# A change to a kernel

A Trainium2 kernel in Tile. Each change is traced through the code before it is run; then its result is given, and at the end why.

## The inputs

From the reference program:

~~~python
D_MODEL = 2048
BATCH = 1
SEQ = 256
DEPTH = 1
D_RNN = 2048
RNN_BLOCKS = 16
RNN_BLOCK_W = D_RNN // RNN_BLOCKS
CONV_W = 4
LRU_C = 8.0
HEAD_DIM = 128
HEADS_PER_GROUP = 8
DILATED_GROUPS = ((128, 1), (512, 4), (2048, 16))
N_GROUPS = len(DILATED_GROUPS)
N_ATTN_HEADS = N_GROUPS * HEADS_PER_GROUP
D_QKV = N_ATTN_HEADS * HEAD_DIM
D_ATTN_OUT = HEADS_PER_GROUP * HEAD_DIM
ATTN_BLOCK = 128
ROPE_THETA = 500000.0
ROT_DIM = HEAD_DIM // 4
NORM_EPS = 1e-6
SPLIT_SIZES = (D_RNN, D_RNN, D_QKV, D_QKV, D_QKV, D_ATTN_OUT, D_MODEL, D_MODEL)
D_IN_TOTAL = 2 * D_RNN + 3 * D_QKV + D_ATTN_OUT + 2 * D_MODEL
kernel_name = "hybrid_rglru_dilated_attn_block"
_drawn_inputs = setup_inputs
def setup_inputs(seed: int = 0) -> dict:
    key = jax.random.key(seed)
    ks = jax.random.split(key, 16)
    f32 = jnp.float32
    nrm = lambda k, shape, scale: jax.random.normal(k, shape, f32) * scale
    u = jax.random.uniform(ks[8], (DEPTH, D_RNN), f32, 0.9, 0.999)
    s = u ** (1.0 / LRU_C)
    lru_lambda = jnp.log(s) - jnp.log1p(-s)
    return {
        "x": jax.random.normal(ks[0], (BATCH, SEQ, D_MODEL), f32),
        "ln_pre_g": 1.0 + nrm(ks[1], (DEPTH, D_MODEL), 0.02),
        "w_in": nrm(ks[2], (DEPTH, D_MODEL, D_IN_TOTAL), D_MODEL ** -0.5),
        "conv_w": nrm(ks[3], (DEPTH, CONV_W, D_RNN), CONV_W ** -0.5),
        "conv_b": nrm(ks[4], (DEPTH, D_RNN), 0.02),
        "w_rg": nrm(ks[5], (DEPTH, RNN_BLOCKS, RNN_BLOCK_W, RNN_BLOCK_W), RNN_BLOCK_W ** -0.5),
        "b_rg": nrm(ks[6], (DEPTH, D_RNN), 0.02),
        "w_ig": nrm(ks[7], (DEPTH, RNN_BLOCKS, RNN_BLOCK_W, RNN_BLOCK_W), RNN_BLOCK_W ** -0.5),
        "b_ig": nrm(ks[9], (DEPTH, D_RNN), 0.02),
        "lru_lambda": lru_lambda,
        "w_rnn_out": nrm(ks[10], (DEPTH, D_RNN, D_MODEL), D_RNN ** -0.5),
        "w_attn_out": nrm(ks[11], (DEPTH, D_ATTN_OUT, D_MODEL), D_ATTN_OUT ** -0.5),
        "w_o": nrm(ks[12], (DEPTH, D_MODEL, D_MODEL), D_MODEL ** -0.5),
        "ln_post_g": 1.0 + nrm(ks[13], (DEPTH, D_MODEL), 0.02),
    }
def setup_inputs(seed=0):
    import zlib
    import numpy as np
    out = dict(_drawn_inputs(seed))
    spreads = {}
    factors = {'b_rg': 8.0, 'b_ig': 8.0, 'ln_post_g': 3.925}
    for name, (base, spread) in spreads.items():
        noise = np.random.default_rng([zlib.crc32(name.encode()), seed]).standard_normal(out[name].shape)
        drawn = base * np.exp(spread * noise) if base else spread * noise
        out[name] = __import__('jax').numpy.asarray(drawn.astype(out[name].dtype))
    for name, factor in factors.items():
        out[name] = (out[name] * factor).astype(out[name].dtype)
    return out
~~~

## The kernel

This version passes the check below. Lines that stand in the diff are not repeated here, as marked.

~~~python
import math
from contextlib import ExitStack
import concourse.bass as bass
import concourse.tile as tile
from concourse import mybir
from concourse._compat import with_exitstack
F32 = mybir.dt.float32
F32R = mybir.dt.float32r
AF = mybir.ActivationFunctionType
ALU = mybir.AluOpType
AX = mybir.AxisListType
P = 128
D = 2048
S = 256
NK = D // P
GRP = 512
HD = 128
NH = 8
NG = 3
ROT = 32
EPS = 1e-6
SCALE = HD ** -0.5
OFF_RX = 0
OFF_RG = 2048
OFF_Q = 4096
OFF_K = OFF_Q + 3072
OFF_V = OFF_K + 3072
OFF_AG = OFF_V + 3072
OFF_GR = OFF_AG + 1024
OFF_GA = OFF_GR + 2048
CW, CB, BR, BI, LAM, GP = 0, 4, 5, 6, 7, 8
NPAR = 9
# ... lines 33 to 39 stand in the diff
                                          mybir.EngineType.Pool}))
    const = ctx.enter_context(tc.tile_pool(name="const", bufs=1))
    big = ctx.enter_context(tc.tile_pool(name="big", bufs=1))
    raw = ctx.enter_context(tc.tile_pool(name="raw", bufs=3))
    spl = ctx.enter_context(tc.tile_pool(name="spl", bufs=4))
# ... lines 45 to 73 stand in the diff
    def tick():
        now[0] += 1
        heavy = True
        for job in list(jobs):
            if job[0] <= now[0] and (heavy or job[2]):
                heavy = heavy and job[2]
                step(job)
    def step(job):
        try:
            d = next(job[1])
            job[2] = isinstance(d, float)
            job[0] = now[0] + int(d)
        except StopIteration:
            jobs.remove(job)
    def spawn(gen):
        job = [now[0], gen, False]
        jobs.append(job)
        step(job)
    def finish_jobs():
        while jobs:
            tick()
    ones = const.tile([P, P], F32, name="ones")
    nc.gpsimd.memset(ones, 1.0)
    first = const.tile([P, 1], F32, name="first")
    nc.scalar.activation(first, ones[:, 0:1], AF.Copy)
    warm = ps_aux.tile([P, GRP], F32, name="warm", tag="aux")
    for _ in range(WARM):
# ... lines 101 to 107 stand in the diff
            nc.sync.dma_start(par_sb, par)
# ... lines 109 to 129 stand in the diff
            c0 = g * 1024 + half * GRP
            plan += [(w_in, OFF_Q + c0, NK, f"q{g}{half}"), (w_in, OFF_K + c0, NK, f"k{g}{half}")]
        plan += [(w_in, OFF_V + g * 1024 + half * GRP, NK, f"v{g}{half}") for g in range(NG)]
        plan.append((w_in, OFF_AG + half * GRP, NK, f"ag{half}"))
    plan += [(w_in, OFF_GA + j * GRP, NK, f"ga{j}") for j in range(4)]
    for j in range(4):
        plan += [(w_in, OFF_RX + j * GRP, NK, f"rx{j}"), (w_in, OFF_RG + j * GRP, NK, f"rg{j}")]
        if j < 2:
            plan += [(w_attn_out, jj * GRP, 8, f"ao{jj}") for jj in (2 * j, 2 * j + 1)]
        elif j == 2:
            plan.append((w_in, OFF_GR, NK, "gr0"))
    plan += [(w_in, OFF_GR + j * GRP, NK, f"gr{j}") for j in range(1, 4)]
    plan += [(w_rnn_out, j * GRP, NK, f"ro{j}") for j in range(4)]
    plan += [(w_o, j * GRP, range(3), f"o{j}") for j in range(2)] + [(w_o, j * GRP, [3], f"o{j}") for j in range(2)]
    plan += [(w_o, j * GRP, NK, f"o{j}") for j in range(2, 4)]
    def raw_stream():
        first = True
        for w, col0, nk, tag in plan:
            for kq in range(nk // 4) if isinstance(nk, int) else nk:
                t = raw.tile([P, 4, GRP], F32, name=f"raw_{tag}_{kq}", tag="raw")
                n = 4 if not first else 1 if kq == 0 else 2
                xs = load_x(kq, n) if first else iter(())
                for k0 in range(0, 4, n):
                    if n > 1:
                        next(xs, None)
                    r0 = (kq * 4 + k0) * P
                    nc.sync.dma_start(t[:, k0:k0 + n, :], w[r0:r0 + n * P, col0:col0 + GRP]
                                      .rearrange("(k p) n -> p k n", p=P))
                    if n == 1:
                        next(xs)
                yield tag, kq * 4, n, t, xs
            first = False
    def weight_stream():
        raws, queue = raw_stream(), []
        while True:
            while len(queue) < 3:
                r = next(raws, None)
                if r is None:
                    break
                queue.append(r)
            if not queue:
                return
            tag, kk0, n, t, xs = queue[0]
            for k in range(0, 4, 2):
                h = spl.tile([P, 2, GRP], F32R, name=f"wh_{tag}_{kk0 + k}", tag="wh")
                l = spl.tile([P, 2, GRP], F32R, name=f"wl_{tag}_{kk0 + k}", tag="wl")
                m = min(n, 2)
                for i in range(0, 2, m):
                    if m == 2:
                        next(xs, None)
                    src = t[:, k + i:k + i + m, :]
                    nc.scalar.activation(h[:, i:i + m, :], src, AF.Copy)
                    nc.vector.tensor_tensor(l[:, i:i + m, :], src, h[:, i:i + m, :].bitcast(F32), op=ALU.subtract)
                    if m == 1:
                        next(xs)
                if k == 2:
                    queue.pop(0)
                    for r in raws:
                        queue.append(r)
                        break
                yield tag, kk0 + k, [(h[:, kk, :], l[:, kk, :]) for kk in range(2)]
    stream = weight_stream()
    ready = []
    def next_pair(tag):
        while len(ready) <= AHEAD:
            p = next(stream, None)
            if p is None:
                break
            ready.append(p)
        p = ready.pop(0)
        assert p[0] == tag
        return p[1], p[2]
    def mm_tok(acc, t, k, lh, ll, wh, wl, nk):
        ts = slice(t * P, (t + 1) * P)
        acc = acc[t] if isinstance(acc, list) else acc[:, t, :]
# ... lines 205 to 211 stand in the diff
            k0, pair = next_pair(tag)
# ... lines 213 to 256 stand in the diff
        lam = par_sb[:, LAM, :]
        e, z, z2, acc = (sp[:, i, :] for i in range(4))
        yield 3
        nc.vector.tensor_scalar(z, lam, -1.0, None, op0=ALU.mult)
        nc.vector.tensor_tensor(z, z, lam, op=ALU.max)
        nc.scalar.activation(e, z, AF.Exp, scale=-1.0)
        yield 1
        nc.vector.tensor_scalar(z, e, 2.0, None, op0=ALU.add)
        nc.vector.reciprocal(z, z)
        nc.vector.tensor_tensor(z, z, e, op=ALU.mult)
        nc.vector.tensor_tensor(z2, z, z, op=ALU.mult)
        nc.vector.tensor_scalar(acc, z2, 1.0 / 19, 1.0 / 17, op0=ALU.mult, op1=ALU.add)
        for n in (15, 13, 11, 9, 7, 5, 3, 1):
            nc.vector.tensor_tensor(acc, acc, z2, op=ALU.mult)
            nc.vector.tensor_scalar(acc, acc, 1.0 / n, None, op0=ALU.add)
            if n % 4 == 3:
                yield 2
        nc.vector.tensor_tensor(acc, acc, z, op=ALU.mult)
# ... lines 275 to 284 stand in the diff
        for i, w in enumerate((w_rg, w_ig)):
            nc.sync.dma_start(gw[:, i * 512:(i + 1) * 512].rearrange("p (n d) -> p n d", d=P),
# ... lines 287 to 303 stand in the diff
        yield 1
        xch, xcl = split(xc, f"xc{j}")
        yield 2
        rt, it = bigt(f"rt{j}"), bigt(f"it{j}")
        for c in range(4):
            if c:
                yield 1
            n = j * 4 + c
            cs = slice(c * S, (c + 1) * S)
            pg = ps_aux.tile([P, 2, S], F32, name=f"pg{n}", tag="aux")
            for i in range(2):
                ws = slice((i * 4 + c) * P, (i * 4 + c + 1) * P)
                nc.tensor.matmul(pg[:, i, :], gwh[:, ws], xch[:, cs], start=(i == 0), stop=False, skip_group_check=True)
                nc.tensor.matmul(pg[:, i, :], gwh[:, ws], xcl[:, cs], start=False, stop=False, skip_group_check=True)
# ... lines 318 to 324 stand in the diff
            if c == 2:
                yield 2
            n = j * 4 + c
# ... lines 328 to 334 stand in the diff
        nc.scalar.activation(th, th, AF.Sqrt, scale=-1.0)
        yield 2
        nc.vector.tensor_tensor(it, it, th, op=ALU.mult)
        yield 1
        h = bigt(f"h{j}")
        hsv[j] = h
        for c in range(4):
            cs = slice(c * S, (c + 1) * S)
# ... lines 343 to 363 stand in the diff
    qkv = {}
# ... lines 365 to 371 stand in the diff
            r = work.tile([P, 4, 4, 32], F32, name=f"{kind}r{g}{half}{t}", tag="rope")
            nc.scalar.activation(r.rearrange("p e h j -> p h e j"), acc[:, t, :].rearrange("p (h e j) -> p h e j", h=4, e=4),
                                 AF.Copy, scale=rstd[:, t:t + 1])
            m = work.tile([P, 2, 4, ROT], F32, name=f"{kind}m{g}{half}{t}", tag="ropem")
            rot = r[:, 0]
            cosb = trig_sb[:, t, 0, :].unsqueeze(1).to_broadcast([P, 4, ROT])
            nc.vector.tensor_tensor(m[:, 0], rot, cosb, op=ALU.mult)
            for o in range(2):
                sn = trig_sb[:, t, 1, o * hf:(o + 1) * hf].unsqueeze(1).to_broadcast([P, 4, hf])
# ... lines 381 to 394 stand in the diff
    def v_group(g, half, acc):
        v = bigt(f"v{g}{half}")
        v4 = v.rearrange("p (t h d) -> p t h d", t=2, d=HD)
        for t in range(2):
            nc.scalar.activation(v4[:, t].rearrange("p h d -> p (h d)"), acc[:, t, :], AF.Copy,
                                 scale=rstd[:, t:t + 1])
        qkv["v", g, half] = v4
    sgate = {}
    def attn_gate(half, acc):
        z = bigt(f"agz{half}")
        sg = bigt(f"ags{half}")
        z3, s3 = (a.rearrange("p (t n) -> p t n", n=GRP) for a in (z, sg))
        for t in range(2):
            nc.scalar.activation(z3[:, t], acc[:, t, :], AF.Copy, scale=rstd[:, t:t + 1])
            nc.scalar.activation(s3[:, t], acc[:, t, :], AF.Sigmoid, scale=rstd[:, t:t + 1])
        nc.vector.tensor_tensor(z, z, sg, op=ALU.mult)
        sgate[half] = z3
    prob, rden = {}, {}
    def scores(half, hh):
        h = half * 4 + hh
        while ("k", 2, half) not in qkv or ("q", 2, half) not in qkv:
            yield 1
        rden[h] = const.tile([P, 2, 4], F32, name=f"rd{h}")
        (qh, ql), (kh, kl) = qkv["q", 0, half], qkv["k", 0, half]
        exs = []
        for t in range(2):
            if t:
                yield 1
            ts = slice(t * P, (t + 1) * P)
            st = rden[h][:, t]
            ss = ps_aux.tile([P, GRP], F32, name=f"ss{h}{t}", tag="aux")
            nc.tensor.matmul(ss[:, :S], qh[:, hh, ts], kh[:, hh, :], start=True, stop=False)
            nc.tensor.matmul(ss[:, :S], qh[:, hh, ts], kl[:, hh, :], start=False, stop=False)
            nc.tensor.matmul(ss[:, :S], ql[:, hh, ts], kh[:, hh, :], start=False, stop=True)
            for g in (1, 2):
                nc.tensor.matmul(ss[:, (g + 1) * P:(g + 2) * P], qkv["q", g, half][:, hh, ts],
                                 qkv["k", g, half][:, t, :, hh, :], start=True, stop=True)
            sm = work.tile([P, GRP], F32, name=f"sm{h}{t}", tag="sm")
            nc.vector.tensor_tensor_reduce(out=sm, in0=ss, in1=mask_sb[:, t], scale=1.0, scalar=-3e38, op0=ALU.add,
                                           op1=ALU.max, accum_out=st[:, 0:1])
            nc.vector.tensor_scalar(st[:, 1:2], st[:, 0:1], -SCALE, None, op0=ALU.mult)
            ex = work.tile([P, GRP], F32, name=f"ex{h}{t}", tag="ex")
            nc.scalar.activation(ex.rearrange("p (e c j) -> p c e j", e=4, c=4),
                                 sm.rearrange("p (c e j) -> p c e j", c=4, e=4),
                                 AF.Exp, bias=st[:, 1:2], scale=SCALE, accum_out=st[:, 2:3])
            exs.append(ex)
# ... lines 441 to 452 stand in the diff
        h = half * 4 + hh
        if hh == 0:
            og[half] = [work.tile([P, 4, 4, 32], F32, name=f"og{half}{t}", tag="og") for t in range(2)]
        oo = ps_aux.tile([P, GRP], F32, name=f"oo{h}", tag="aux")
        for t in range(2):
            ts = slice(t * P, (t + 1) * P)
            for c, (g, kt) in enumerate(((0, 0), (0, 1), (1, t), (2, t))):
                nc.tensor.matmul(oo[:, ts], prob[h][:, t, c, :], qkv["v", g, half][:, kt, hh, :],
                                 start=(c == 0 and t == 0), stop=(c == 3), skip_group_check=True)
        for t in range(2):
            ts = slice(t * P, (t + 1) * P)
            nc.vector.scalar_tensor_tensor(og[half][t][:, :, hh, :], oo[:, ts].rearrange("p (e j) -> p e j", e=4),
                                           rden[h][:, t, 3:4],
                                           sgate[half][:, t, hh * HD:(hh + 1) * HD].rearrange("p (e j) -> p e j", e=4),
                                           op0=ALU.mult, op1=ALU.mult)
# ... lines 468 to 476 stand in the diff
        yield n
        yield from gen
    for half in range(2):
        for g in range(NG):
            if half == 0 and g == 0:
                spawn(norm_stats("q", proj_tok(xh, xl, NK, "q00")))
                nc.sync.dma_start(trig_sb, trig)
                nc.sync.dma_start(mask_sb, masks)
                spawn(qk_group("k", g, half, proj_tok(xh, xl, NK, "k00")))
            else:
                spawn(qk_group("q", g, half, proj_tok(xh, xl, NK, f"q{g}{half}")))
# ... lines 488 to 507 stand in the diff
        for t in range(2):
            nc.vector.tensor_tensor(ya[j][:, t], acc[:, t, :], ya[j][:, t], op=ALU.mult)
# ... lines 510 to 517 stand in the diff
        elif j == 2:
            gr.append(gate(0, "gr"))
    for j in range(1, 4):
        gr.append(gate(j, "gr"))
# ... lines 522 to 528 stand in the diff
            nc.vector.tensor_tensor(m3[:, t], acc[:, t, :], m3[:, t], op=ALU.mult)
# ... lines 530 to 537 stand in the diff
            mh[j * 4 + c], ml[j * 4 + c] = (a[:, c * S:(c + 1) * S] for a in (h, l))
    gp = [bigt(f"gp{i}") for i in range(2)]
    xres = [[bigt(f"xres{t}{i}") for i in range(2)] for t in range(2)]
    def load_last():
        for i in range(2):
            nc.sync.dma_start(gp[i], g_post[i * 1024:(i + 1) * 1024].partition_broadcast(P))
# ... lines 544 to 550 stand in the diff
    spawn(after(2, load_last()))
    y = [[bigt(f"y{t}{i}") for i in range(2)] for t in range(2)]
    fin = const.tile([P, 2, 8], F32, name="fin")
    def square(j, t, acc):
        s2 = work.tile([P, GRP], F32, name=f"sq{j}{t}", tag="sm")
        nc.scalar.activation(s2, acc, AF.Square, accum_out=fin[:, t, j:j + 1])
    def gain(j, t, acc):
        cs = slice((j % 2) * GRP, (j % 2 + 1) * GRP)
        nc.vector.tensor_tensor(y[t][j // 2][:, cs], acc, gp[j // 2][:, cs], op=ALU.mult)
    def last(t, acc):
        f = fin[:, t]
        square(3, t, acc)
        nc.scalar.activation(f[:, 5:6], f[:, 3:4], AF.Sqrt, bias=f[:, 4:5], scale=1.0 / D)
        nc.vector.reciprocal(f[:, 6:7], f[:, 5:6])
        hw = GRP // 2
        for j, c0, c1 in ((1, 0, hw), (1, hw, GRP), (0, 0, GRP), (2, 0, GRP), (3, 0, GRP)):
            if j == 3:
                gain(3, t, acc)
            cs = slice((j % 2) * GRP + c0, (j % 2) * GRP + c1)
            yj, xj = y[t][j // 2][:, cs], xres[t][j // 2][:, cs]
            if j == 0:
                nc.scalar.activation(yj, yj, AF.Copy, scale=f[:, 6:7])
                nc.gpsimd.tensor_tensor(yj, yj, xj, op=ALU.add)
            else:
                nc.vector.scalar_tensor_tensor(yj, yj, f[:, 6:7], xj, op0=ALU.mult, op1=ALU.add)
        for j, c0, c1 in ((1, 0, hw), (1, hw, GRP), (2, 0, GRP), (0, 0, GRP), (3, 0, GRP)):
            cs = slice((j % 2) * GRP + c0, (j % 2) * GRP + c1)
            nc.sync.dma_start(out[t * P:(t + 1) * P, j * GRP + c0:j * GRP + c1], y[t][j // 2][:, cs])
    accs = [proj_tok(mh, ml, NK, f"o{j}", steps=6) for j in range(2)]
    for j in range(3):
        acc = proj_tok(mh, ml, NK, f"o{j}", *((accs[j], 2) if j < 2 else ()))
        for t in range(2):
            square(j, t, acc[:, t, :])
            gain(j, t, acc[:, t, :])
    finish_jobs()
    for t in range(2):
        nc.vector.tensor_reduce(fin[:, t, 4:5], fin[:, t, 0:3], axis=AX.X, op=ALU.add)
        nc.vector.tensor_scalar(fin[:, t, 4:5], fin[:, t, 4:5], 1.0 / D, EPS, op0=ALU.mult, op1=ALU.add)
    acc = [ps_aux.tile([P, GRP], F32, name=f"acc_o3{t}", tag="aux") for t in range(2)]
    held = []
    for i in range(NK // 2):
        k0, pair = next_pair("o3")
        if i < NK // 4:
            for kk, (wh, wl) in enumerate(pair):
                for t in range(2):
                    mm_tok(acc, t, k0 + kk, mh, ml, wh, wl, NK)
        else:
            held.append((k0, pair))
    for t in range(2):
        for k0, pair in held:
# ... lines 601 to 611 stand in the diff
        own = tok[t * P:(t + 1) * P][None, :]
        d0 = q - tok[None, :]
        d1 = q - own
        masks[t, :, :S][(d0 >= 0) & (d0 <= 128)] = 0.0
        masks[t, :, S:S + P][(d1 >= 0) & (d1 % 4 == 0) & (d1 <= 512)] = 0.0
        masks[t, :, S + P:][(d1 >= 0) & (d1 % 16 == 0) & (d1 <= 2048)] = 0.0
    half = ROT // 2
    inv = np.exp(np.float32(-math.log(500000.0)) * np.arange(half, dtype=np.float32) * np.float32(2.0 / ROT))
    ang = tok.astype(np.float32)[:, None] * inv[None, :].astype(np.float32)
    cos, sin = np.cos(ang), np.sin(ang)
    trig = np.stack([np.concatenate([cos, cos], 1), np.concatenate([-sin, sin], 1)], 1).astype(np.float32)
    trig = trig.reshape(2, P, 2, ROT).transpose(1, 0, 2, 3)
    return np.ascontiguousarray(masks.transpose(1, 0, 2)), np.ascontiguousarray(trig)
def kernel(x, ln_pre_g, w_in, conv_w, conv_b, w_rg, b_rg, w_ig, b_ig, lru_lambda,
           w_rnn_out, w_attn_out, w_o, ln_post_g):
    import numpy as np
# ... lines 628 to 640 stand in the diff
    nc = bacc.Bacc("TRN2", target_bir_lowering=False, num_devices=1)
    arrays, args = {}, []
    for name in _INS:
        a = np.ascontiguousarray(given[name])
        arrays[f"in_{name}_dram"] = a
        args.append(nc.dram_tensor(f"in_{name}_dram", a.shape, mybir.dt.from_np(a.dtype), kind="ExternalInput").ap())
    args.append(nc.dram_tensor("out_0_dram", (S, D), F32, kind="ExternalOutput").ap())
    with tile.TileContext(nc, schedule_with_timeline_sim=True) as tc:
# ... lines 649 to 652 stand in the diff
~~~

## The check

Each version is built for the chip and then run in the instruction-level simulator with its race detector on. The run must end, and the outputs must be finite and agree with the reference within bounds. A version can fail by a data race, a semaphore race, a deadlock, NaN or inf, wrong values, a read of memory that it has not written, or a refusal by the build. The simulator fills memory that was never written with NaN and refuses most reads of bytes that still belong to an earlier tile. Tile gives a tile its slot at its first write; tiles of one tag take their slots in the order in which the code first writes them, while other ready work may be reordered; a deadlock over slots is found when the kernel is built. The race detector takes semaphore waits and drains, with what follows from them, as order. Queue order serves between TensorE's matmuls and transposes, except in the row-tile case below; on another engine it does not order a compute instruction's write after an earlier compute instruction's read, whatever the distance. It also counts as data races, when nothing orders them, two engines on one PSUM bank and 32-partition quadrant, reads included; two matmuls from different row tiles of one tiling mode into one bank and quadrant; and two Pool instructions in which different Q7 cores both read or both write the same 16 partitions, the cores being counted from each operand's start partition. A wait on an engine's compute instruction covers its earlier compute instructions. Most reads of SBUF or PSUM bytes last written under another tensor's name are refused, padding included.

## Change 1, to the kernel above

~~~diff
--- before.py
+++ after.py
@@ -33,7 +33,7 @@
 WARM = 11
 AHEAD = 3
 @with_exitstack
-def hybrid_block(ctx: ExitStack, tc: tile.TileContext, x, xt, par, g_post, w_in, w_rg, w_ig,
+def hybrid_block(ctx: ExitStack, tc: tile.TileContext, xc_rows, xct, xn_rows, xnt, par, g_post, w_in, w_rg, w_ig,
                  w_rnn_out, w_attn_out, w_o, masks, trig, out):
     nc = tc.nc
     ctx.enter_context(tc.manual_schedule(engines={mybir.EngineType.SP, mybir.EngineType.PE, mybir.EngineType.Activation, mybir.EngineType.DVE,
@@ -45,29 +45,40 @@
     work = ctx.enter_context(tc.tile_pool(name="work", bufs=2))
     ps_acc = ctx.enter_context(tc.tile_pool(name="ps_acc", bufs=2, space=bass.MemoryType.PSUM))
     ps_aux = ctx.enter_context(tc.tile_pool(name="ps_aux", bufs=4, space=bass.MemoryType.PSUM))
-    NBIG = 28
+    NBIG = 29
     def bigt(name, dt=F32):
         return big.tile([P, 1024], dt, name=name, tag="big", bufs=NBIG)
-    def split(src, name, eng=None):
+    def split(src, name):
         h, l = bigt(f"{name}h", F32R), bigt(f"{name}l", F32R)
         nc.scalar.activation(h, src, AF.Copy)
-        (eng or nc.vector).tensor_tensor(l, src, h.bitcast(F32), op=ALU.subtract)
+        nc.vector.tensor_tensor(l, src, h.bitcast(F32), op=ALU.subtract)
         return h, l
-    def turn(dst, srcs, name):
-        tr = work.tile([P, 2, 4, P], F32, name=f"tr{name}", tag="turn")
-        for t in range(2):
-            nc.vector.transpose(tr[:, t].rearrange("p e n -> p (e n)"), srcs[t])
-        d4 = dst.rearrange("p (t b n) -> p t b n", t=2, b=4)
-        for b in range(4):
-            yield 1.0
-            for e in range(4):
-                nc.sync.dma_start(d4[e * 32:(e + 1) * 32, :, b, :], tr[b * 32:(b + 1) * 32, :, e, :])
+    class Turn:
+        def __init__(self, dst, name):
+            self.dst = dst
+            self.tr = work.tile([P, 2, 4, P], F32, name=f"tr{name}", tag="turn")
+        def take(self, t, src):
+            nc.vector.transpose(self.tr[:, t].rearrange("p e n -> p (e n)"), src)
+        def ship(self):
+            d4 = self.dst.rearrange("p (t b n i) -> p t b (n i)", t=2, b=4, n=4)
+            for b in range(4):
+                yield 1.0
+                for e in range(4):
+                    nc.sync.dma_start(d4[e * 32:(e + 1) * 32, :, b, :], self.tr[b * 32:(b + 1) * 32, :, e, :])
     def split_turned(t, name):
         h, l = bigt(f"{name}h", F32R), bigt(f"{name}l", F32R)
         src, h4, l4 = (a.rearrange(f"p ({o}) -> p u c i", u=8, c=4, i=32)
                        for a, o in ((t, "u c i"), (h, "c u i"), (l, "c u i")))
         nc.scalar.activation(h4, src, AF.Copy)
         nc.vector.tensor_tensor(l4, src, h4.bitcast(F32), op=ALU.subtract)
+        return h, l
+    def split_in_time(t, name):
+        h, l = bigt(f"{name}h", F32R), bigt(f"{name}l", F32R)
+        s5 = t.rearrange("p (r w c i) -> p w c r i", r=4, w=2, c=4, i=32)
+        h5, l5 = (a.rearrange("p (c w i r) -> p w c r i", r=4, w=2, c=4, i=32) for a in (h, l))
+        for w in range(2):
+            nc.scalar.activation(h5[:, w], s5[:, w], AF.Copy)
+            nc.vector.tensor_tensor(l5[:, w], s5[:, w], h5[:, w].bitcast(F32), op=ALU.subtract)
         return h, l
     jobs = []
     now = [0]
@@ -101,7 +112,11 @@
         nc.tensor.matmul(warm[:, 0:P], ones, ones, start=True, stop=True)
     par_sb = const.tile([P, NPAR, NK], F32, name="par_sb")
     xh, xl = [], []
-    sq = [bigt("sq0"), bigt("sq1")]
+    def split_x(t, h, l, q, k):
+        s = slice(k * S, (k + 1) * S)
+        gk = par_sb[:, GP, q * 4 + k:q * 4 + k + 1]
+        nc.scalar.activation(h[:, s], t[:, s], AF.Copy, scale=gk)
+        nc.vector.scalar_tensor_tensor(l[:, s], t[:, s], gk, h[:, s].bitcast(F32), op0=ALU.mult, op1=ALU.subtract)
     def load_x(q, n):
         t, h, l = bigt(f"xr{q}"), bigt(f"xh{q}", F32R), bigt(f"xl{q}", F32R)
         if q == 0:
@@ -109,21 +124,36 @@
         for k0 in range(0, 4, n):
             r0 = q * 512 + k0 * P
             nc.sync.dma_start(t[:, k0 * S:(k0 + n) * S].rearrange("p (k n) -> p k n", n=S),
-                              xt[r0:r0 + n * P, :].rearrange("(k p) n -> p k n", p=P))
+                              xct[r0:r0 + n * P, :].rearrange("(k p) n -> p k n", p=P))
             yield
         for k in range(4):
             s = slice(k * S, (k + 1) * S)
-            gk = par_sb[:, GP, q * 4 + k:q * 4 + k + 1]
-            nc.scalar.activation(h[:, s], t[:, s], AF.Copy, scale=gk)
-            nc.vector.scalar_tensor_tensor(l[:, s], t[:, s], gk, h[:, s].bitcast(F32), op0=ALU.mult, op1=ALU.subtract)
+            split_x(t, h, l, q, k)
             xh.append(h[:, s])
             xl.append(l[:, s])
-            if k == 3:
-                nc.gpsimd.tensor_tensor(sq[min(q, 1)], t, t, op=ALU.mult)
-                if q:
-                    nc.gpsimd.tensor_tensor(sq[0], sq[0], sq[1], op=ALU.add)
             if (k + 1) % n == 0 or n == 4:
                 yield
+    nh, nl = [], []
+    def load_in_time():
+        ts = [bigt(f"xnr{q}") for q in range(2)]
+        def fetch(q):
+            nc.sync.dma_start(ts[q].rearrange("p (k n) -> p k n", n=S),
+                              xnt[q * 512:(q + 1) * 512, :].rearrange("(k p) n -> p k n", p=P))
+        fetch(0)
+        yield
+        fetch(1)
+        yield
+        for q in range(4):
+            h, l = bigt(f"nh{q}", F32R), bigt(f"nl{q}", F32R)
+            if q >= 2:
+                ts.append(bigt(f"xnr{q}"))
+                fetch(q)
+            for k in range(4):
+                split_x(ts[q], h, l, q, k)
+                nh.append(h[:, k * S:(k + 1) * S])
+                nl.append(l[:, k * S:(k + 1) * S])
+                if k % 2:
+                    yield
     plan = []
     for half in range(2):
         for g in range(NG):
@@ -205,7 +235,7 @@
         nc.tensor.matmul(acc, lh[k][:, ts], wh, start=(k == 0), stop=False)
         nc.tensor.matmul(acc, lh[k][:, ts], wl, start=False, stop=False)
         nc.tensor.matmul(acc, ll[k][:, ts], wh, start=False, stop=(k == nk - 1))
-    def proj_tok(lh, ll, nk, tag, acc=None, steps=None):
+    def proj_tok(lh, ll, nk, tag, acc=None, steps=None, along=iter(())):
         if acc is None:
             acc = ps_acc.tile([P, 2, GRP], F32, name=f"acc_{tag}", tag="acc")
         for _ in range(steps or nk // 2):
@@ -213,44 +243,30 @@
             for kk, (wh, wl) in enumerate(pair):
                 for t in range(2):
                     mm_tok(acc, t, k0 + kk, lh, ll, wh, wl, nk)
-            tick()
-        return acc
-    def proj_chan(tag):
-        acc = ps_acc.tile([P, 4, S], F32, name=f"acc_{tag}", tag="acc")
-        for _ in range(NK // 2):
-            k0, pair = next_pair(tag)
-            for kk, (wh, wl) in enumerate(pair):
-                k = k0 + kk
-                for c in range(4):
-                    cs = slice(c * P, (c + 1) * P)
-                    nc.tensor.matmul(acc[:, c, :], wh[:, cs], xh[k], start=(k == 0 and c % 2 == 0),
-                                     stop=False, skip_group_check=True)
-                    nc.tensor.matmul(acc[:, c, :], wh[:, cs], xl[k], start=False, stop=False,
-                                     skip_group_check=True)
-                    nc.tensor.matmul(acc[:, c, :], wl[:, cs], xh[k], start=False, stop=(k == NK - 1),
-                                     skip_group_check=True)
+            next(along, None)
             tick()
         return acc
     mask_sb = const.tile([P, 2, GRP], F32, name="mask_sb")
     trig_sb = const.tile([P, 2, 2, ROT], F32, name="trig_sb")
     rstd = const.tile([P, 2], F32, name="rstd")
-    rstd_bc = const.tile([P, S], F32, name="rstd_bc")
+    rstd_t = const.tile([P, 2], F32, name="rstd_t")
+    def row_stats(dst, rows, name):
+        ss = const.tile([P, 2, 2], F32, name=f"ss{name}")
+        xs = [[bigt(f"xs{name}{t}{i}") for i in range(2)] for t in range(2)]
+        for t in range(2):
+            for i in range(2):
+                nc.sync.dma_start(xs[t][i], rows[t * P:(t + 1) * P, i * 1024:(i + 1) * 1024])
+        yield 2
+        for t in range(2):
+            for i in range(2):
+                nc.scalar.activation(xs[t][i], xs[t][i], AF.Square, accum_out=ss[:, t, i:i + 1])
+                yield 1
+        nc.vector.tensor_reduce(dst, ss, axis=AX.X, op=ALU.add)
+        nc.vector.tensor_scalar(dst, dst, 1.0 / D, EPS, op0=ALU.mult, op1=ALU.add)
+        nc.scalar.activation(dst, dst, AF.Sqrt)
+        nc.vector.reciprocal(dst, dst)
     def norm_stats(kind, acc):
-        s = sq[0]
-        nc.gpsimd.tensor_tensor(s[:, 0:512], s[:, 0:512], s[:, 512:1024], op=ALU.add)
-        nc.gpsimd.tensor_tensor(s[:, 0:256], s[:, 0:256], s[:, 256:512], op=ALU.add)
-        yield 5
-        pb = ps_aux.tile([P, 512], F32, name="pb", tag="aux")
-        nc.tensor.matmul(pb[:, 0:S], ones, s[:, 0:S], start=True, stop=True)
-        for t in range(2):
-            nc.tensor.matmul(pb[:, S + t:S + t + 1], s[:, t * P:(t + 1) * P], ones[:, 0:1], start=False, stop=True,
-                             skip_group_check=True)
-        for dst, src in ((rstd_bc, pb[:, 0:S]), (rstd, pb[:, S:S + 2])):
-            nc.vector.tensor_scalar(dst, src, 1.0 / D, EPS, op0=ALU.mult, op1=ALU.add)
-        for dst in (rstd_bc, rstd):
-            nc.scalar.activation(dst, dst, AF.Sqrt)
-            nc.vector.reciprocal(dst, dst)
-        yield 1
+        yield from row_stats(rstd, xc_rows, "c")
         yield from qk_group(kind, 0, 0, acc)
     sp = const.tile([P, 4, NK], F32, name="sp")
     def softplus():
@@ -275,10 +291,6 @@
         nc.vector.tensor_scalar(e, lam, -1.0, 0.0, op0=ALU.mult, op1=ALU.max)
         nc.vector.scalar_tensor_tensor(e, acc, 2.0, e, op0=ALU.mult, op1=ALU.add)
         nc.vector.tensor_scalar(e, e, -8.0, None, op0=ALU.mult)
-    def natural(ap):
-        return ap.rearrange("p (l q r) -> p r q l", l=16, q=4, r=4)
-    def classes(ap):
-        return ap.rearrange("p (r q l) -> p r q l", l=16, q=4, r=4)
     hsv = {}
     def load_gates(j):
         gw = bigt(f"gw{j}")
@@ -287,17 +299,27 @@
                               w[j * 4:j * 4 + 4].rearrange("n c d -> c n d"))
         return gw
     def rnn_front(j, acc, gw, nsp):
+        ut = bigt(f"ut{j}")
+        turned = Turn(ut, f"u{j}")
+        for t in range(2):
+            if t:
+                yield 1
+            r = work.tile([P, 4, 4, 32], F32, name=f"ur{j}{t}", tag="rope")
+            nc.scalar.activation(r.rearrange("p e n j -> p n e j"), acc[:, t, :].rearrange("p (n e j) -> p n e j", n=4, e=4),
+                                 AF.Copy, scale=rstd_t[:, t:t + 1])
+            turned.take(t, r.rearrange("p e n j -> p (e n j)"))
+        yield from turned.ship()
         u, xc = bigt(f"u{j}"), bigt(f"xc{j}")
-        for c in range(4):
-            cs = slice(c * S, (c + 1) * S)
-            nc.vector.tensor_tensor(natural(u[:, cs]), classes(acc[:, c, :]), classes(rstd_bc), op=ALU.mult)
-        gwh, gwl = split(gw, f"gw{j}", nc.gpsimd)
+        yield 1
+        gwh, gwl = split(gw, f"gw{j}")
+        yield 3
+        nc.scalar.activation(u.rearrange("p (n v i) -> p v n i", n=4, v=8), ut.rearrange("p (v n i) -> p v n i", v=8, n=4), AF.Copy)
         for c in range(4):
             yield 1
             n, c0 = j * 4 + c, c * S
             def pp(i):
                 return par_sb[:, i, n:n + 1]
-            nc.gpsimd.tensor_scalar(xc[:, c0:c0 + S], u[:, c0:c0 + S], pp(CW + 3), pp(CB), op0=ALU.mult, op1=ALU.add)
+            nc.scalar.activation(xc[:, c0:c0 + S], u[:, c0:c0 + S], AF.Identity, scale=pp(CW + 3), bias=pp(CB))
             for back in (1, 2, 3):
                 nc.vector.scalar_tensor_tensor(xc[:, c0 + back:c0 + S], u[:, c0:c0 + S - back], pp(CW + 3 - back),
                                                xc[:, c0 + back:c0 + S], op0=ALU.mult, op1=ALU.add)
@@ -318,7 +340,7 @@
                 nc.tensor.matmul(pg[:, i, :], gwl[:, ws], xch[:, cs], start=False, stop=True, skip_group_check=True)
             nc.scalar.activation(rt[:, cs], pg[:, 0, :], AF.Sigmoid, bias=par_sb[:, BR, n:n + 1])
             nc.scalar.activation(it[:, cs], pg[:, 1, :], AF.Sigmoid, bias=par_sb[:, BI, n:n + 1])
-        nc.gpsimd.tensor_tensor(it, it, xc, op=ALU.mult)
+        nc.vector.tensor_tensor(it, it, xc, op=ALU.mult)
         yield 1
         a, th = bigt(f"a{j}"), bigt(f"th{j}")
         for c in range(4):
@@ -328,7 +350,7 @@
             cs = slice(c * S, (c + 1) * S)
             nc.scalar.activation(a[:, cs], rt[:, cs], AF.Exp, scale=nsp[:, n:n + 1])
             nc.scalar.activation(th[:, cs], rt[:, cs], AF.Tanh, scale=nsp[:, n:n + 1])
-        nc.gpsimd.tensor_tensor(rt, a, a, op=ALU.mult)
+        nc.scalar.activation(rt, a, AF.Square)
         yield 2
         nc.vector.scalar_tensor_tensor(th, rt, 1.0, th, op0=ALU.add, op1=ALU.mult)
         yield 1
@@ -343,21 +365,29 @@
             nc.vector.tensor_tensor_scan(h[:, cs], a[:, cs], it[:, cs], 0.0, ALU.mult, ALU.add)
     rnn_h, rnn_l = {}, {}
     def rnn_back(j, acc):
-        z = bigt(f"z{j}")
-        z4 = z.rearrange("p (c n) -> p c n", n=S)
-        nc.vector.tensor_tensor(z4, acc, rstd_bc.unsqueeze(1).to_broadcast([P, 4, S]), op=ALU.mult)
-        sg = bigt(f"sg{j}")
-        nc.scalar.activation(sg, z, AF.Sigmoid)
-        nc.gpsimd.tensor_tensor(z, z, sg, op=ALU.mult)
-        yield 2
+        zt = bigt(f"zt{j}")
+        turned = Turn(zt, f"z{j}")
+        for t in range(2):
+            if t:
+                yield 1
+            z = work.tile([P, 4, 4, 32], F32, name=f"zr{j}{t}", tag="rope")
+            sg = work.tile([P, 4, 4, 32], F32, name=f"sg{j}{t}", tag="ex")
+            src = acc[:, t, :].rearrange("p (n e j) -> p n e j", n=4, e=4)
+            for o, f in ((z, AF.Copy), (sg, AF.Sigmoid)):
+                nc.scalar.activation(o.rearrange("p e n j -> p n e j"), src, f, scale=rstd_t[:, t:t + 1])
+            z, sg = (o.rearrange("p e n j -> p (e n j)") for o in (z, sg))
+            nc.vector.tensor_tensor(z, z, sg, op=ALU.mult)
+            turned.take(t, z)
+        yield from turned.ship()
+        yield 3
         while j not in hsv:
             yield 1
         yield 1
-        for c in range(4):
-            cs = slice(c * S, (c + 1) * S)
-            nc.vector.tensor_tensor(classes(z[:, cs]), classes(z[:, cs]), natural(hsv[j][:, cs]), op=ALU.mult)
-        yield 1
-        h, l = split(z, f"rn{j}", nc.gpsimd)
+        z = bigt(f"z{j}")
+        z4, h4 = (o.rearrange("p (n v i) -> p n v i", n=4, v=8) for o in (z, hsv[j]))
+        nc.vector.tensor_tensor(z4, zt.rearrange("p (v n i) -> p n v i", v=8, n=4), h4, op=ALU.mult)
+        yield 1
+        h, l = split(z, f"rn{j}")
         for c in range(4):
             rnn_h[j * 4 + c] = h[:, c * S:(c + 1) * S]
             rnn_l[j * 4 + c] = l[:, c * S:(c + 1) * S]
@@ -365,7 +395,7 @@
     def qk_group(kind, g, half, acc):
         tr = bigt(f"{kind}T{g}{half}")
         hf = ROT // 2
-        rs = []
+        turned = Turn(tr, f"{kind}{g}{half}")
         for t in range(2):
             if t:
                 yield 1
@@ -381,14 +411,14 @@
                 nc.vector.tensor_tensor(m[:, 1, :, o * hf:(o + 1) * hf], rot[:, :, (1 - o) * hf:(2 - o) * hf], sn,
                                         op=ALU.mult)
             nc.vector.tensor_tensor(rot, m[:, 0], m[:, 1], op=ALU.add)
-            rs.append(r.rearrange("p e h j -> p (e h j)"))
-        yield from turn(tr, rs, f"{kind}{g}{half}")
+            turned.take(t, r.rearrange("p e h j -> p (e h j)"))
+        yield from turned.ship()
         yield 5
         if g == 0:
             qkv[kind, g, half] = tuple(a.rearrange("p (c n) -> p c n", c=4) for a in split_turned(tr, f"{kind}s{half}"))
         elif kind == "q":
             q = bigt(f"qc{g}{half}")
-            nc.gpsimd.tensor_copy(q.rearrange("p (h u i) -> p u h i", h=4, u=8), tr.rearrange("p (u h i) -> p u h i", u=8, h=4))
+            nc.scalar.activation(q.rearrange("p (h u i) -> p u h i", h=4, u=8), tr.rearrange("p (u h i) -> p u h i", u=8, h=4), AF.Copy)
             qkv[kind, g, half] = q.rearrange("p (h n) -> p h n", h=4)
         else:
             qkv[kind, g, half] = tr.rearrange("p (t b h i) -> p t b h i", t=2, b=4, h=4)
@@ -441,12 +471,15 @@
         yield 1
         nc.vector.reciprocal(rden[h][:, :, 3:4], rden[h][:, :, 2:3])
         pt = bigt(f"pt{h}")
-        yield from turn(pt, exs, f"p{h}")
+        turned = Turn(pt, f"p{h}")
+        for t in range(2):
+            turned.take(t, exs[t])
+        yield from turned.ship()
         yield 3
         prob[h] = bigt(f"pr{h}").rearrange("p (t c n) -> p t c n", t=2, c=4)
         for t in range(2):
-            nc.gpsimd.tensor_copy(prob[h][:, t].rearrange("p c (b i) -> p b c i", b=4),
-                                  pt[:, t * GRP:(t + 1) * GRP].rearrange("p (b c i) -> p b c i", b=4, c=4))
+            nc.scalar.activation(prob[h][:, t].rearrange("p c (b i) -> p b c i", b=4),
+                                 pt[:, t * GRP:(t + 1) * GRP].rearrange("p (b c i) -> p b c i", b=4, c=4), AF.Copy)
     aoh, aol = {}, {}
     og = {}
     def weighted(half, hh):
@@ -468,9 +501,12 @@
         if hh == 3:
             yield 1
             ot = bigt(f"ot{half}")
-            yield from turn(ot, [o.rearrange("p e h j -> p (e h j)") for o in og[half]], f"o{half}")
+            turned = Turn(ot, f"o{half}")
+            for t in range(2):
+                turned.take(t, og[half][t].rearrange("p e h j -> p (e h j)"))
+            yield from turned.ship()
             yield 3
-            h, l = split_turned(ot, f"at{half}")
+            h, l = split_in_time(ot, f"at{half}")
             for c in range(4):
                 aoh[half * 4 + c], aol[half * 4 + c] = (a[:, c * S:(c + 1) * S] for a in (h, l))
     def after(n, gen):
@@ -488,20 +524,23 @@
                 spawn(qk_group("k", g, half, proj_tok(xh, xl, NK, f"k{g}{half}")))
         for hh in range(4):
             spawn(after(3, scores(half, hh)))
+        if half:
+            spawn(row_stats(rstd_t, xn_rows, "t"))
         for g in range(NG):
             v_group(g, half, proj_tok(xh, xl, NK, f"v{g}{half}"))
-        attn_gate(half, proj_tok(xh, xl, NK, f"ag{half}"))
+        x2 = load_in_time() if half else iter(())
+        attn_gate(half, proj_tok(xh, xl, NK, f"ag{half}", along=x2))
         for hh in range(4):
             spawn(after(2, weighted(half, hh)))
-    def gate(j, nm):
-        acc = proj_tok(xh, xl, NK, f"{nm}{j}")
+    def gate(j, nm, along=iter(())):
+        acc = proj_tok(nh, nl, NK, f"{nm}{j}", along=along)
         s = bigt(f"{nm}{j}").rearrange("p (t n) -> p t n", n=GRP)
         for t in range(2):
-            nc.scalar.activation(s[:, t], acc[:, t, :], AF.Sigmoid, scale=rstd[:, t:t + 1])
+            nc.scalar.activation(s[:, t], acc[:, t, :], AF.Sigmoid, scale=rstd_t[:, t:t + 1])
         return s
     nsp = sp[:, 0, :]
     spawn(after(2, softplus()))
-    ya = [gate(j, "ga") for j in range(4)]
+    ya = [gate(j, "ga", x2) for j in range(4)]
     finish_jobs()
     def y_attn(j):
         acc = proj_tok(aoh, aol, 8, f"ao{j}")
@@ -510,8 +549,8 @@
     gr = []
     for j in range(4):
         gw = load_gates(j)
-        spawn(rnn_front(j, proj_chan(f"rx{j}"), gw, nsp))
-        spawn(rnn_back(j, proj_chan(f"rg{j}")))
+        spawn(rnn_front(j, proj_tok(nh, nl, NK, f"rx{j}"), gw, nsp))
+        spawn(rnn_back(j, proj_tok(nh, nl, NK, f"rg{j}")))
         if j < 2:
             y_attn(2 * j)
             y_attn(2 * j + 1)
@@ -522,7 +561,8 @@
     finish_jobs()
     mh, ml = {}, {}
     def merge(j, acc):
-        m3, mt, ms = gr[j], bigt(f"mt{j}"), []
+        m3, mt = gr[j], bigt(f"mt{j}")
+        turned = Turn(mt, f"m{j}")
         for t in range(2):
             if t:
                 yield 1
@@ -530,8 +570,8 @@
             m = work.tile([P, GRP], F32, name=f"m{j}{t}", tag="ex")
             nc.vector.tensor_tensor(m.rearrange("p (e c j) -> p c e j", e=4, c=4), *(
                 a[:, t].rearrange("p (c e j) -> p c e j", c=4, e=4) for a in (m3, ya[j])), op=ALU.add)
-            ms.append(m)
-        yield from turn(mt, ms, f"m{j}")
+            turned.take(t, m)
+        yield from turned.ship()
         yield 3
         h, l = split_turned(mt, f"m{j}")
         for c in range(4):
@@ -544,7 +584,7 @@
             yield 5
         for t in range(2):
             for i in range(2):
-                nc.sync.dma_start(xres[t][i], x[t * P:(t + 1) * P, i * 1024:(i + 1) * 1024])
+                nc.sync.dma_start(xres[t][i], xn_rows[t * P:(t + 1) * P, i * 1024:(i + 1) * 1024])
                 yield 4
     for j in range(4):
         spawn(merge(j, proj_tok(rnn_h, rnn_l, NK, f"ro{j}")))
@@ -601,11 +641,11 @@
             for kk, (wh, wl) in enumerate(pair):
                 mm_tok(acc, t, k0 + kk, mh, ml, wh, wl, NK)
         last(t, acc[t])
-_INS = ["x", "xt", "par", "g_post", "w_in", "w_rg", "w_ig", "w_rnn_out", "w_attn_out", "w_o", "masks", "trig"]
+_INS = ["xc_rows", "xct", "xn_rows", "xnt", "par", "g_post", "w_in", "w_rg", "w_ig", "w_rnn_out", "w_attn_out", "w_o", "masks", "trig"]
 def _constants():
     import numpy as np
     n = np.arange(S)
-    tok = (n // 64) + 4 * ((n % 64) // 16) + 16 * (n % 16)
+    tok = (n // 64) + 4 * (n % 64)
     masks = np.full((2, P, GRP), -1e30, np.float32)
     for t in range(2):
         q = tok[t * P:(t + 1) * P][:, None]
@@ -628,13 +668,14 @@
     import concourse.bacc as bacc
     from concourse.bass_utils import run_bass_kernel_spmd as run
     x = np.asarray(x)
-    xp = np.ascontiguousarray(x[0].reshape(16, 4, 4, D).transpose(2, 1, 0, 3).reshape(S, D))
+    xn = x[0]
+    xp = np.ascontiguousarray(xn.reshape(64, 4, D).transpose(1, 0, 2).reshape(S, D))
     rows = [np.asarray(conv_w)[0], np.asarray(conv_b), np.asarray(b_rg), np.asarray(b_ig),
             np.asarray(lru_lambda), np.asarray(ln_pre_g)]
     par = np.concatenate(rows, 0).reshape(NPAR, NK, P).transpose(2, 0, 1)
     masks, trig = _constants()
     given = {
-        "x": xp, "xt": xp.T, "par": par, "g_post": np.asarray(ln_post_g)[0], "w_in": np.asarray(w_in)[0],
+        "xc_rows": xp, "xct": xp.T, "xn_rows": xn, "xnt": xn.T, "par": par, "g_post": np.asarray(ln_post_g)[0], "w_in": np.asarray(w_in)[0],
         "w_rg": np.asarray(w_rg)[0], "w_ig": np.asarray(w_ig)[0], "w_rnn_out": np.asarray(w_rnn_out)[0],
         "w_attn_out": np.asarray(w_attn_out)[0], "w_o": np.asarray(w_o)[0], "masks": masks, "trig": trig,
     }
@@ -649,4 +690,4 @@
         hybrid_block(tc, *args)
     r = run(nc, [arrays], core_ids=[0])
     got = r.results[0]["out_0_dram"]
-    return np.ascontiguousarray(got.reshape(4, 4, 16, D).transpose(2, 1, 0, 3)).reshape(1, S, D)
+    return got.reshape(1, S, D)
~~~

### Trace

**Step 1. The diff in order.**
- Signature: `x, xt` become `xc_rows, xct, xn_rows, xnt`.
- `NBIG` goes from 28 to 29. `turn` becomes the class `Turn` (tag "turn", `work`, bufs=2), opened by `take` and closed by `ship`. `split_in_time` is new.
- `split_x` is factored out of `load_x`. The `sq` sums go. `load_in_time` fills `nh`, `nl` from `xnt`.
- `proj_tok` gains `along`. `proj_chan` is removed.
- `rstd_bc` is replaced by `rstd_t`. `row_stats` squares loaded rows.
- `rnn_front` and `rnn_back` read a token-major `acc` in two halves with `yield 1` between, then turn it.
- `qk_group`, `scores`, `weighted` and `merge` use `Turn`. Pool work moves to ACT and DVE.
- `gate`, rx and rg use `nh, nl`. `tok`, the host permutation and the output order change.

**Step 2. Is the new token order consistent?** `tok = (n // 64) + 4 * (n % 64)`, and `reshape(64, 4, D).transpose(1, 0, 2)` puts token 4l+r at row 64r+l. Row 65 is token 5 in both. Each 128-row tile holds two whole residues mod 4, so own-tile keys cover dilations 4 and 16. The masks and trig follow `tok`.

**Step 3. Do Turn and split_in_time index correctly?** `tr` holds, at partition 32b+j and columns (t, e, 32h+i), the source value of token 32b+i at (e, h, j). `ship` moves it to partition 32e+j, columns (t b h i). Source and destination are both [32, 2, 128]. `split_in_time` reads `(r w c i)`: row n = 64r+32w+i is token 4(32w+i)+r, and `(c w i r)` is exactly that. The attention output therefore lands in natural time, as do `nh`, `ga` and the RNN.

**Step 4. Are `nh`, `nl` written before they are read?** `load_in_time` yields twice, then twice per q. The 8 `next` calls in `ag1` produce q = 0, 1, 2, which is 12 entries. `ga0` needs `nh[12]` at its seventh pair, and its earlier `next(along)` calls have added q = 3. `rstd_t` is spawned before v of half 1, with about 32 ticks before its first use. That closes.

**Step 5. Are the new operands legal?** `AF.Identity` takes [P,1] scale and bias, which the Trainium skill's ScalarE page allows. The narrowed work leaves Pool, and Pool never touches PSUM. `sg` in tag "ex" and `z` in "rope" live within one step. Nothing is found here.

**Step 6. Can three Turns be open on two "turn" slots, or an `acc` be held too long?** All engines are in `manual_schedule`. `tick` runs at most one heavy step per tick, in list order; only jobs that yielded a float (`ship`) are exempt. Before the change both RNN halves read their whole `acc` at spawn. Now the second half follows `yield 1`, so it competes for the heavy step. `ps_acc` has bufs=2.

Heavy steps of the front after its second half and four light ships: gw split (yield 3), u copy (1), four convs (1 each), xc split (2), four gates (1 each), a/th (2), rest and square (2), th (1), Sqrt (2), product (1), scans. The back: second half, four ships, yield 3, then `while j not in hsv: yield 1`, a heavy step at every free tick, then two more steps.

**Step 7. j = 0 by hand.** Ticks count from the spawn of front 0; `finish_jobs()` emptied the list before.
- Front 0: second half 1, ships 2–5, gw split 6, u copy 9, convs 10–13, xc split 14 (due 16).
- Back 0 spawns at 8. Its second half first gets a heavy step at 15; ships 16–19.
- Front 0 continues at 16–19, 20, 22, 24, 25, 27, and its scans are at 28. Back 0 polls at 23 and 26, sees `hsv` at 29, and ends at 31.
- ao0 covers 8–12 and ao1 covers 12–16. `acc_ao1` is first written with `acc_rg0` still unread until 15, but `acc_ao0` has been consumed at 12. Given a free pool, its slot serves. This point alone does not decide.

**Step 8. j = 1.** Front 1 spawns at 24. Ticks 25–31 all go to front 0 and back 0, so its second half is read at 32. Back 1 spawns at 32 and gets its second half at 33. ao2 starts after tick 32, so the `acc_rx1` slot is releasable just in time. Front 1: ships 33–36, gw 37, u copy 40, convs 41–44, xc split 45, gates 47–50, then 51, 53, 55, 56, 58, scans 59. Back 1 polls at 46, 52, 54, 57, sees `hsv` at 60, and runs 61 and 62.

**Step 9. j = 2.** Front 2 spawns at 48 (rx2 ends there). Ticks 49–62 are all taken: 49, 50, 51 by front 1, 52 by back 1, 53 front, 54 back, 55, 56 front, 57 back, 58, 59 front, 60–62 back. Front 2's read of `acc[:, 1, :]` is issued at 63. Back 2 spawns at 56 and its second half comes at 64.

The code then goes `elif j == 2: gr.append(gate(0, "gr"))`, whose `proj_tok` starts right after spawn 56. `acc_gr0`'s first matmul is issued before tick 57. The two slots belong to `acc_rx2` (read left until 63) and `acc_rg2` (read left until 64). Neither is released by anything already issued, so free pool or rotation makes no difference.

**Step 10. Could ACT still reach the reads while PE waits?** The reads are ACT instructions issued at ticks 63 and 64, inside gr0's eight pairs. With `AHEAD = 3`, the matmul of pair p is preceded by the split of p+3. The next pair issues the split of p+4, whose `wh` tile needs one of `spl`'s four slots, namely that of pair p, freed only by the blocked matmul of p. `manual_schedule` lists Activation, so the ACT read at 63, written after that split, stands behind it. The cycle is: gr0's matmul, the release of `acc_rx2`/`acc_rg2`, the ACT read, the split of p+4, gr0's matmul.

**Step 11. Remaining places.** Open Turns never exceed two in the counts above (front 2 and back 2 at 56–67). `merge` kept its halves and yields. In `scores` both takes fall in one step. The `big` total depends on many lifetimes and is not needed.

**Step 12. Weighing.** Layouts, masks, operands and first writes close. The slot cycle at gr0 follows from printed yields and counts and holds on any timing, since it is a cycle in issue order. The forecast is a deadlock over `ps_acc` slots, found when the kernel is built.

Verdict before the run: it deadlocks (chance of passing: 5 in 100).

### Result

The version deadlocked.

~~~text
DeadlockException: Deadlock detected!
Tile acc_gr0_5987 (needed by I-5994, InstMatmult from kernel.py::235) is waiting for a slot of tag 'acc' of pool 'ps_acc' (bufs=2); all of that tag's slots are held by acc_rg2_5810, acc_rx2_5628.
Tile wh_gr0_8_6006 (needed by I-6008, InstActivation from kernel.py::211) is waiting for a slot of tag 'wh' of pool 'spl' (bufs=4); all of that tag's slots are held by wh_gr0_0_5927, wh_gr0_2_5943, wh_gr0_4_5962, wh_gr0_6_5988.
Tile raw_rx3_1_6027 (needed by I-6028, InstDMACopy from kernel.py::186) is waiting for a slot of tag 'raw' of pool 'raw' (bufs=3); all of that tag's slots are held by raw_gr0_2_5908, raw_gr0_3_5947, raw_rx3_0_5992.
If the tiles on a line above must be live at the same time, raise bufs= for their tag or give some of them another tag.
  line 689, in kernel: with tile.TileContext(nc, schedule_with_timeline_sim=True) as tc:
~~~

## Trying a fix

Steps 9 and 10 found this: `acc_rx2` and `acc_rg2`, the message's two holders, keep unread second halves behind `yield 1` while `acc_gr0` needs a slot. The waiting `wh_gr0_8` is the split that blocks ACT. Both halves must be read at the spawn.

~~~diff
--- before.py
+++ after.py
@@ -303,6 +303,4 @@
         turned = Turn(ut, f"u{j}")
         for t in range(2):
-            if t:
-                yield 1
             r = work.tile([P, 4, 4, 32], F32, name=f"ur{j}{t}", tag="rope")
             nc.scalar.activation(r.rearrange("p e n j -> p n e j"), acc[:, t, :].rearrange("p (n e j) -> p n e j", n=4, e=4),
@@ -369,6 +367,4 @@
         turned = Turn(zt, f"z{j}")
         for t in range(2):
-            if t:
-                yield 1
             z = work.tile([P, 4, 4, 32], F32, name=f"zr{j}{t}", tag="rope")
             sg = work.tile([P, 4, 4, 32], F32, name=f"sg{j}{t}", tag="ex")
~~~

Every `acc_rx` and `acc_rg` read is now issued before the next projection, so no slot of theirs waits on a job. Ships stay light, so each Turn closes four ticks after its spawn, before the next opens. Recounting the `big` tiles gives about 28 of 29 near tick 93, during front 3's gates, assuming the left-out lines add none. That narrow margin, and values the build never reached, are the remaining risks. Chance of passing: 82 in 100.

The patched version passed the check.

The run confirms that reading both halves at the spawn cures the fault, and that no other check fails; the patched version was not run on a chip. It gives up the yield between the halves and nothing else of the change. Neither hunk was tested alone. A third `acc` slot does not fit as the pools stand: two of two banks and four `aux` tiles fill PSUM's eight. Another place is the yield's value, since `tick` exempts floats; so the sentence above that both halves must be read at the spawn says more than the run shows.

## Why change 1 failed

The rule is in the code: `if job[0] <= now[0] and (heavy or job[2])` lets one heavy step run per tick, in list order, and exempts only a job that last yielded a float. A read placed after `yield 1` therefore waits in every tick in which an older job has a heavy step due. Before the change `rnn_front` and `rnn_back` read their whole `acc` in the spawn step, ahead of any yield.

On a chip. The build stops while the instructions are being ordered, so no program exists and nothing reaches a chip.

The trace in hindsight. Steps 6 to 10 decided it, and a recount gives the same ticks. One number is false: step 4's "about 32 ticks before its first use". The three v projections, `ag1` and `ga0` come to 24 + 8 + 8 = 40 ticks before the first gate reads `rstd_t`. That step also assumed, without counting the competing heavy jobs, that `row_stats` finishes in time. Step 11 left the `big` total open. The patched version, which differs only by the two removed yields, shows in the simulator that `row_stats` is in time and that the layouts of steps 2 and 3 are right. It settles the `big` total only for its own order of steps, since the removed yields shift the tiles' lifetimes.

To carry over. When a job that read its whole PSUM accumulator at spawn is changed to read part of it after a yield, count by the job scheduler's own rules when that read is issued, and compare it with the next first write that needs the pool's slot and with the splits queued ahead of it on the reading engine.
